# A change to a kernel

A Trainium2 kernel in Tile. Each change is traced through the code before it is run; then its result is given, and at the end why.

## The inputs

From the reference program:

~~~python
D_MODEL = 1024
BATCH = 1
SEQ = 256
DEPTH = 2
GRID_W = 64
CTX_LEN = 256
EPS = 1e-6
NEG_INF = -1e30
POOL_GROUPS = 4
POOL_GROUP_DIM = 128
POOL_DIM = POOL_GROUPS * POOL_GROUP_DIM
POOL_WINDOWS = (2, 4, 8, 16)
HEAD_DIM = 64
N_HEADS = 8
N_KV_HEADS = 2
GQA_GROUP = N_HEADS // N_KV_HEADS
Q_DIM = N_HEADS * HEAD_DIM
KV_DIM = N_KV_HEADS * HEAD_DIM
AB_IN_DIM = POOL_DIM + Q_DIM + 2 * KV_DIM
AB_OUT_DIM = POOL_DIM + Q_DIM
WINDOW = 128
BLOCK = 128
ROPE_THETA = 10000.0
GDN_HEADS = 8
GDN_HEAD_DIM = 128
GDN_DIM = GDN_HEADS * GDN_HEAD_DIM
CONV_K = 5
CHUNK = 64
GDN_IN_DIM = 4 * GDN_DIM + 4 * GDN_HEADS
D_FF = 2816
N_EXPERTS = 8
TOP_K = 2
D_EXPERT = 3584
kernel_name = 'hybrid_pool_swa_gdn_moe_dit'
_drawn_inputs = setup_inputs
def setup_inputs(seed: int = 0) -> dict:
    key = jax.random.key(seed)
    ks = jax.random.split(key, 40)
    f32 = jnp.float32
    D = D_MODEL
    def nrm(i, shape, scale):
        return jax.random.normal(ks[i], shape, f32) * scale
    def gain(i, n):
        return 1.0 + 0.05 * jax.random.normal(ks[i], (n,), f32)
    dt = jnp.exp(jax.random.uniform(ks[27], (2, GDN_HEADS), f32, minval=math.log(1e-3), maxval=math.log(1e-1)))
    dt_bias = dt + jnp.log(-jnp.expm1(-dt))
    return {
        'x': nrm(0, (BATCH, SEQ, D), 1.0),
        'c': nrm(1, (BATCH, D), 1.0),
        'ctx': nrm(2, (BATCH, CTX_LEN, D), 1.0),
        'c_ctx': nrm(3, (D,), 1.0),
        'l0_mod_w': nrm(4, (D, 6 * D), 0.5 * D ** -0.5),
        'l0_mod_b': nrm(5, (6 * D,), 0.02),
        'l0_mix_pre': gain(6, D),
        'l0_mix_post': gain(7, D),
        'l0_ffn_pre': gain(8, D),
        'l0_ffn_post': gain(9, D),
        'l0_w_in': nrm(10, (D, AB_IN_DIM), D ** -0.5),
        'l0_pool_w': nrm(11, (POOL_GROUPS, POOL_GROUP_DIM, POOL_GROUP_DIM), POOL_GROUP_DIM ** -0.5),
        'l0_pool_scale': gain(12, POOL_DIM),
        'l0_sinks': nrm(13, (N_HEADS,), 0.5),
        'l0_w_out': nrm(14, (AB_OUT_DIM, D), AB_OUT_DIM ** -0.5),
        'l0_ffn_w1': nrm(15, (D, D_FF), D ** -0.5),
        'l0_ffn_w3': nrm(16, (D, D_FF), D ** -0.5),
        'l0_ffn_w2': nrm(17, (D_FF, D), D_FF ** -0.5),
        'l1_mod_w': nrm(18, (D, 6 * D), 0.5 * D ** -0.5),
        'l1_mod_b': nrm(19, (6 * D,), 0.02),
        'l1_mix_pre': gain(20, D),
        'l1_mix_post': gain(21, D),
        'l1_ffn_pre': gain(22, D),
        'l1_ffn_post': gain(23, D),
        'l1_w_in': nrm(24, (D, GDN_IN_DIM), D ** -0.5),
        'l1_conv_w': nrm(25, (CONV_K, 3 * GDN_DIM), CONV_K ** -0.5),
        'l1_a_log': jnp.log(jax.random.uniform(ks[26], (2, GDN_HEADS), f32, minval=1.0, maxval=16.0)),
        'l1_dt_bias': dt_bias,
        'l1_out_norm': gain(28, GDN_HEAD_DIM),
        'l1_w_out': nrm(29, (GDN_DIM, D), GDN_DIM ** -0.5),
        'l1_router': nrm(30, (D, N_EXPERTS), D ** -0.5),
        'l1_moe_w1': nrm(31, (N_EXPERTS, D, D_EXPERT), D ** -0.5),
        'l1_moe_w3': nrm(32, (N_EXPERTS, D, D_EXPERT), D ** -0.5),
        'l1_moe_w2': nrm(33, (N_EXPERTS, D_EXPERT, D), D_EXPERT ** -0.5),
    }
def setup_inputs(seed=0):
    import zlib
    import numpy as np
    out = dict(_drawn_inputs(seed))
    spreads = {}
    factors = {'l0_sinks': 8.0, 'l1_mix_post': 2.87, 'l1_ffn_post': 4.36, 'l1_out_norm': 2.668}
    for name, (base, spread) in spreads.items():
        noise = np.random.default_rng([zlib.crc32(name.encode()), seed]).standard_normal(out[name].shape)
        drawn = base * np.exp(spread * noise) if base else spread * noise
        out[name] = jnp.asarray(drawn.astype(out[name].dtype))
    for name, factor in factors.items():
        out[name] = (out[name] * factor).astype(out[name].dtype)
    return out
~~~

## The kernel

This version passes the check below. Parts that the changes do not touch are left out, as marked.

~~~python
import math
from contextlib import ExitStack
import numpy as np
import concourse.bass as bass
import concourse.tile as tile
from concourse import mybir
from concourse._compat import with_exitstack
F32 = mybir.dt.float32
F32R = mybir.dt.float32r
I32 = mybir.dt.int32
AF = mybir.ActivationFunctionType
OP = mybir.AluOpType
AX = mybir.AxisListType
P = 128
D = 1024
KD = D // P
SEQ = 256
CTX = 256
T = SEQ + CTX
EPS = 1e-6
FFB = 22
NE = 8
FE = 3584
NCH = FE // 512
HD = 128
# ... lines 26 to 32 stand in the diff
    parts = {}
    parts["ident"] = np.eye(P)
    sel = np.zeros((P, 2, P))
    for r in range(2):
        sel[p % 32 == r, r, :] = 1.0
    parts["sel"] = sel.reshape(P, -1)
    parts["tri"] = (p[:, None] <= p[None, :]).astype(float)
    parts["trir"] = (p[:, None] >= p[None, :]).astype(float)
    parts["tris"] = (p[:, None] < p[None, :]).astype(float)
    parts["iota"] = np.broadcast_to(p[None, :], (P, P)).astype(float)
    parts["m16"] = ((p[:, None] % 32) // 16 == np.arange(32)[None, :] // 16).astype(float)
    parts["expand"] = np.repeat((p[:, None] // 16 == np.arange(8)[None, :]).astype(float), 16, 1)
    parts["m64"] = ((p[:, None] // 64 == p[None, :] // 64) & (p[:, None] // 16 != p[None, :] // 16)).astype(float)
    parts["id16"] = (p[:, None] % 16 == np.arange(16)[None, :]).astype(float)
    parts["ew"] = np.broadcast_to(np.arange(NE, 0, -1.0)[None, :], (P, NE))
    cols, at = [], 0
    for name, a in parts.items():
# ... lines 50 to 52 left out
        cols.append(a)
    return np.concatenate(cols, 1)
def _mixer_constants():
    half = 32
    inv = np.float32(10000.0) ** (-np.arange(0, half, 2, dtype=np.float32) / np.float32(half))
# ... lines 58 to 61 left out
    for p in range(P):
        d = p % 64
        f = d % 16
        ang = pos[d // 32] * inv[f]
# ... lines 66 to 72 left out
    for g, w in enumerate((2, 4, 8, 16)):
# ... lines 74 to 81 left out
def _layout(i):
# ... lines 83 to 85 left out
    o["ctx"] = a["ctx"][0]
    o["cT"] = np.stack([a["c"][0].reshape(KD, P).T, a["c_ctx"].reshape(KD, P).T], -1)
    for l in ("l0", "l1"):
        o[l + "_mod"] = a[l + "_mod_w"].reshape(2, 4, P, 12, 512).transpose(3, 0, 2, 1, 4).reshape(12, 2, P, 2048)
        o[l + "_modb"] = a[l + "_mod_b"].reshape(12, 512)
        o[l + "_pre"] = np.stack([a[l + "_mix_pre"].reshape(KD, P).T, a[l + "_ffn_pre"].reshape(KD, P).T], 1)
# ... lines 92 to 97 left out
    o["pool_s"] = a["l0_pool_scale"].reshape(4, P).T
# ... lines 99 to 105 left out
    blocks, taps = [], []
    for h0 in range(0, NH, 2):
        for c in (1, 2, 0, 3):
            for h in (h0, h0 + 1):
                at = c * NH * HD + h * HD
                blocks.append(w[:, at:at + HD].reshape(KD, P, HD).transpose(1, 0, 2))
                if c < 3:
                    taps.append(a["l1_conv_w"][:, at:at + HD].T)
    o["w_qkvz"] = np.stack(blocks, 0).reshape(4, 4, 2, P, 1024).transpose(0, 1, 3, 2, 4).reshape(4, 4, P, 2048)
# ... lines 115 to 118 left out
    o["out_norm"] = a["l1_out_norm"].reshape(HD, 1)
# ... lines 120 to 123 left out
    o["moe2"] = a["l1_moe_w2"].reshape(NE, NCH, 2, 2, P, D).transpose(0, 1, 2, 4, 3, 5).reshape(NE, NCH, 2, P, 2048)
    o["w_out1"] = a["l1_w_out"].reshape(4, 2, P, D).transpose(0, 2, 1, 3).reshape(4, P, 2048)
    return {k: np.ascontiguousarray(v) for k, v in o.items()}
class Ctx:
    pass
@with_exitstack
def trunk(ctx, tc, I, out, dbg=None, stop=None):
    nc = tc.nc
    dbg = dbg or {}
# ... lines 133 to 140 stand in the diff
    def psA():
        return pa.tile([P, 512], F32, tag="A", name="psA")
    def psB():
        return pb.tile([P, 512], F32, tag="B", name="psB")
    def f(ap):
        return ap.bitcast(F32)
    def dump(name, ap):
        if name in dbg:
            nc.sync.dma_start(dbg[name], ap)
# ... lines 150 to 154 left out
        at, n = _CONST_COLS[name]
# ... lines 156 to 161 left out
    for l in ("l0", "l1"):
# ... lines 163 to 166 left out
    for l in ("l0", "l1"):
        colm_ = cp.tile([P, 6, KD, 2], F32, name=f"colm_{l}")
        colm[l] = colm_
    def load(src, pool=None):
        t = (pool or rawp).tile([P, 2048], F32, tag="raw", name="raw")
        nc.sync.dma_start(t, src)
        return t
    def split_w(src, n=1024):
        hi = wp.tile([P, n], F32R, tag="whi", name="whi")
        lo = wp.tile([P, n], F32R, tag="wlo", name="wlo")
        S.activation(hi, src, AF.Copy)
        V.tensor_sub(lo, src, f(hi))
        return hi, lo
    def mm3(ps, ah, al, bh, bl, start, stop):
        TE.matmul(ps, ah, bh, start=start, stop=False)
        TE.matmul(ps, ah, bl, start=False, stop=False)
        TE.matmul(ps, al, bh, start=False, stop=stop)
# ... lines 184 to 186 left out
    S.activation(ce, cT, AF.Exp, scale=-1.0)
    V.tensor_scalar(ce, ce, 1.0, None, op0=OP.add)
# ... lines 189 to 192 left out
    def rstd_of(ss, n, scale):
        r = sp.tile([P, n], F32, tag=f"rstd{n}", name="rstd")
        S.activation(r, ss, AF.Ln, bias=eps, scale=scale)
        S.activation(r, r, AF.Exp, scale=-0.5)
        return r
    def prenorm_row(x_, w2):
        ss = sp.tile([P, 2], F32, tag="ss2", name="ss2")
        xn = []
        for i in range(2):
            xn_ = w2()
            S.activation(xn_, x_[:, i * 512:(i + 1) * 512], AF.Square, accum_out=ss[:, i:i + 1])
            xn.append(xn_)
        st = sp.tile([P, 1], F32, tag="ss", name="ss")
        V.tensor_add(st, ss[:, 0:1], ss[:, 1:2])
        r = rstd_of(st, 1, 1.0 / D)
        for i in range(2):
            V.tensor_scalar(xn[i], x_[:, i * 512:(i + 1) * 512], r, None, op0=OP.mult)
        return xn
    def to_hT(xns, streams, ab, hh, hl, w2, c0=0, keep=None):
        A, B = ab
        n = len(xns) * P
        for k in range(KD):
            ps = psA()
            for t, xn in enumerate(xns):
                TE.transpose(ps[:, t * P:(t + 1) * P], xn[k // 4][:, (k % 4) * P:(k % 4 + 1) * P], ident)
            hf = keep[:, k, :] if keep is not None else w2()[:, :n]
            for r, t0, nt in streams:
                cols = slice(t0 * P, (t0 + nt) * P)
                S.activation(hf[:, cols], ps[:, cols], AF.Identity, bias=B[:, k, r:r + 1], scale=A[:, k, r:r + 1])
            V.tensor_copy(hh[k][:, c0:c0 + n], hf)
            V.tensor_sub(hl[k][:, c0:c0 + n], hf, f(hh[k][:, c0:c0 + n]))
    def post_residual(x_, halves, grow, w2):
        ss = sp.tile([P, 2], F32, tag="ss2", name="ss2")
        tmps = []
        for i, ps in enumerate(halves):
            tmp = w2()
            S.activation(tmp, ps, AF.Square, accum_out=ss[:, i:i + 1])
            tmps.append(tmp)
        st = sp.tile([P, 1], F32, tag="ss", name="ss")
        V.tensor_add(st, ss[:, 0:1], ss[:, 1:2])
        r = rstd_of(st, 1, 1.0 / D)
        for i, ps in enumerate(halves):
            tmp = tmps[i]
            V.scalar_tensor_tensor(tmp, ps, r, grow[i], op0=OP.mult, op1=OP.mult)
# ... lines 237 to 239 left out
    for t in range(2):
        x_ = cp.tile([P, D], F32, name=f"x{t}")
        xt.append(x_)
    hp = ctx.enter_context(tc.tile_pool(name="hp", bufs=2))
    bts = []
    for i in range(2):
        bt_ = cp.tile([P, 512], F32, name=f"bt{i}")
        G.memset(bt_, 0.0)
        bts.append(bt_)
    glast = cp.tile([P, D], F32, name="glast")
    def hT_tiles(n=T):
        hi, lo = [], []
        for i in range(2):
            a_ = hp.tile([P, KD // 2, n], F32R, tag="hh", name="hh")
            b_ = hp.tile([P, KD // 2, n], F32R, tag="hl", name="hl")
# ... lines 255 to 258 left out
    wkp = wk.enter_context(tc.tile_pool(name="wkp", bufs=NW))
    gq = wk.enter_context(tc.tile_pool(name="gq", bufs=2))
    l0 = ExitStack()
# ... lines 262 to 270 left out
    def w2():
        return wkp.tile([P, 512], F32, tag="w2", name="w2")
    def mod_chunk(l, j):
        vec, half = j // 2, j % 2
        raws = [load(I[l + "_mod"][j, s]) for s in range(2)]
        bt = bts[j % 2]
        nc.gpsimd.dma_start(bt[0:2, :], I[l + "_modb"][j:j + 1, :].to_broadcast([2, 512]))
        ps = psB()
        for k in range(KD):
            g = k % 4
            TE.matmul(ps[32 * g:32 * g + 32, :], cs[:, k, :], raws[k // 4][:, g * 512:(g + 1) * 512],
                      start=k < 4, stop=k >= 4, tile_position=(0, 32 * g))
        pt = w2()
        V.tensor_add(pt, ps, bt)
        if vec in (2, 5):
            post = w2()
            src = I[l + "_post"][vec // 3:vec // 3 + 1, half * 512:(half + 1) * 512]
            nc.gpsimd.dma_start(post, src.to_broadcast([P, 512]))
            for r in range(2 if l == "l0" else 1):
                key = (l, vec, r)
                dst = glast[:, half * 512:(half + 1) * 512] if key == ("l1", 5, 0) else w2()
                rows.setdefault(key, []).append(dst)
                ps2 = psB()
                TE.matmul(ps2, sel[:, r, :], pt, start=True, stop=True)
                V.tensor_mul(dst, ps2, post)
        else:
            ps2 = psB()
            for b in range(4):
                TE.transpose(ps2[:, b * P:(b + 1) * P], pt[:, b * P:(b + 1) * P], ident)
            v = ps2.rearrange("p (b j q) -> p b q j", b=4, j=4)[:, :, 0:2, :]
            V.tensor_reduce(colm[l][:, vec, half * 4:(half + 1) * 4, :], v, axis=AX.X, op=OP.add)
            if half == 1 and vec in (1, 4):
                A = cp.tile([P, KD, 2], F32, name=f"A_{l}{vec}")
                pre_b = pre[l][:, vec // 3, :, None].to_broadcast([P, KD, 2])
                V.scalar_tensor_tensor(A, colm[l][:, vec], 1.0, pre_b, op0=OP.add, op1=OP.mult)
                AB[l, vec // 3] = (A, colm[l][:, vec - 1])
    hh, hl = hT_tiles()
    with ExitStack() as mx:
# ... lines 309 to 327 left out
        qT = []
# ... lines 329 to 347 left out
                nx = mp.tile([P, 2, 272], F32, tag="us", name="us", bufs=2)
# ... lines 349 to 367 left out
        for s in range(5):
            raw = load(I["w_in"][s])
            for b in range(2):
                blk = 2 * s + b
                wh, wl = split_w(raw[:, b * 1024:(b + 1) * 1024])
# ... lines 373 to 380 left out
                elif blk == 8:
                    kT = rope(ps)
                else:
# ... lines 384 to 389 left out
                    for t2 in range(2):
                        vr = w2()
# ... lines 392 to 402 left out
        def attend(qt, kv):
# ... lines 404 to 435 left out
            for kt in range(nt):
# ... lines 437 to 442 left out
                else:
                    S.activation(pT, ps, AF.Copy)
                TE.matmul(pv, vrow[2 * (k0 // P + kt) + kv], pT, start=kt == 0, stop=kt == nt - 1)
            for hf_ in range(2):
                rr = slice(64 * hf_, 64 * hf_ + 64)
                src = pv[rr, :].rearrange("p (a b q) -> p a b q", a=2, b=2)[:, :, hf_, :]
                for a in range(2):
                    dh = ch[4 + 2 * kv + a][rr, qt * P:(qt + 1) * P]
                    S.activation(dh, src[:, a, :], AF.Copy)
                    V.tensor_sub(cl[4 + 2 * kv + a][rr, qt * P:(qt + 1) * P], src[:, a, :], f(dh))
        mods = [("l0", j) for j in (4, 5, 6, 7, 8, 9)]
        for qt in range(4):
            for kv in range(2):
# ... lines 456 to 458 left out
                if mods:
                    mod_chunk(*mods.pop(0))
        ys = {}
        for n in range(2):
            for t in range(4):
                ys[t, n] = psA() if n == 0 else psB()
            for s in range(2):
                raw = load(I["w_out"][n, s])
                for q in range(2):
                    wh, wl = split_w(raw[:, q * 1024:(q + 1) * 1024])
                    for kk in range(2):
                        k = 4 * s + 2 * q + kk
                        c = slice(kk * 512, (kk + 1) * 512)
                        for t in range(4):
                            tt = slice(t * P, (t + 1) * P)
                            mm3(ys[t, n], ch[k][:, tt], cl[k][:, tt], wh[:, c], wl[:, c], k == 0, k == KD - 1)
        for t in (2, 3, 0, 1):
            post_residual(xt[t], [ys[t, 0], ys[t, 1]], rows["l0", 2, 0 if t < 2 else 1], w2)
    for t in range(4):
        dump(f"xa{t}", xt[t])
    with ExitStack() as fx:
        fp = fx.enter_context(tc.tile_pool(name="fp", bufs=1))
# ... lines 481 to 484 left out
        to_hT([xns[t] for t in range(4)], [(0, 0, 2), (1, 2, 2)], AB["l0", 1], fh, fl, w2)
        gT = [[], []]
        mods = [("l0", 10), ("l0", 11)] + [("l1", j) for j in (0, 1, 2, 3, 6, 7, 8, 9)]
        for fb in range(FFB):
            raw = load(I["ffn13"][fb])
            ps = []
            for i in range(2):
                wh, wl = split_w(raw[:, i * 1024:(i + 1) * 1024])
                p_ = psA()
                for k in range(KD):
                    c = slice(k * P, (k + 1) * P)
                    mm3(p_, wh[:, c], wl[:, c], fh[k][:, :], fl[k][:, :], k == 0, k == KD - 1)
                ps.append(p_)
            sg = fp.tile([P, T], F32, tag="sg", name="sg", bufs=2)
            S.activation(sg, ps[0], AF.Silu)
            for half in range(2):
                if fb % 2 == 0:
                    gT[half].append(w2())
                hs = slice(half * SEQ, (half + 1) * SEQ)
                V.tensor_mul(gT[half][-1][:, (fb % 2) * SEQ:(fb % 2 + 1) * SEQ], sg[:, hs], ps[1][:, hs])
            if mods and fb % 2 == 1:
                mod_chunk(*mods.pop(0))
    def ffn_down(half):
        acc = {}
        for t in range(2):
            for n in range(2):
                acc[t, n] = psA()
        for s in range(FFB // 2):
# ... lines 513 to 515 left out
            S.activation(gh, gT[half][s], AF.Copy)
            V.tensor_sub(gl, gT[half][s], f(gh))
            for q in range(2):
                fb = 2 * s + q
                wh, wl = split_w(raw[:, q * 1024:(q + 1) * 1024])
                for t in range(2):
                    for n in range(2):
                        tt = slice(q * SEQ + t * P, q * SEQ + (t + 1) * P)
                        c = slice(n * 512, (n + 1) * 512)
                        mm3(acc[t, n], gh[:, tt], gl[:, tt], wh[:, c], wl[:, c], fb == 0, fb == FFB - 1)
            yield
        for t in range(2):
            post_residual(xt[2 * half + t], [acc[t, 0], acc[t, 1]], rows["l0", 5, half], w2)
    def stream_hT(half, ps_of):
        xns = [prenorm_row(xt[2 * half + t], w2) for t in range(2)]
        A, B = AB["l1", 0]
        hi = hp.tile([P, KD, SEQ], F32R, tag="hh", name="jh")
        lo = hp.tile([P, KD, SEQ], F32R, tag="hl", name="jl")
        for k2 in range(KD // 2):
            ps = ps_of()
            hf = w2()
            for j in range(2):
                k = 2 * k2 + j
                for t in range(2):
                    TE.transpose(ps[:, (2 * j + t) * P:(2 * j + t + 1) * P],
                                 xns[t][k // 4][:, (k % 4) * P:(k % 4 + 1) * P], ident)
                c = slice(j * SEQ, (j + 1) * SEQ)
                S.activation(hf[:, c], ps[:, c], AF.Identity, bias=B[:, k, half:half + 1], scale=A[:, k, half:half + 1])
            hs = hi[:, 2 * k2:2 * k2 + 2, :].rearrange("p k t -> p (k t)")
            S.activation(hs, hf, AF.Copy)
            V.tensor_sub(lo[:, 2 * k2:2 * k2 + 2, :].rearrange("p k t -> p (k t)"), hf, f(hs))
        return hi, lo
    for _ in ffn_down(1):
        pass
    hid = {1: stream_hT(1, psB)}
    l0.close()
# ... lines 552 to 562 stand in the diff
    nc.gpsimd.dma_start(alog.rearrange("p d t h -> p (d t h)"), I["a_log"].to_broadcast([P, 16]))
    dtb = lp.tile([P, 2, NH], F32, name="dtb")
    nc.gpsimd.dma_start(dtb.rearrange("p d h -> p (d h)"), I["dt_bias"].to_broadcast([P, 16]))
    onorm = lp.tile([P, 1], F32, name="onorm")
    nc.gpsimd.dma_start(onorm, I["out_norm"])
    V.tensor_scalar(onorm, onorm, 0.5, None, op0=OP.mult)
    mhalf = lp.tile([P, 16], F32, name="mhalf")
    V.memset(mhalf, -0.5)
    ones = lp.tile([P, P], F32, name="ones")
    V.memset(ones, 1.0)
    S.activation(alog, alog, AF.Exp)
    raw = rawp.tile([P, 2048], F32, tag="raw", name="raw")
    nc.sync.dma_start(raw[:, :256], I["w_ab"])
    abh = lp.tile([P, 256], F32R, name="abh")
    abl = lp.tile([P, 256], F32R, name="abl")
    S.activation(abh, raw[:, :256], AF.Copy)
# ... lines 579 to 583 left out
    def col(i):
        return slice(i * P, (i + 1) * P)
    def decays(half):
        jh, jl = hid[half]
        ps = psB()
        for k in range(KD):
            c = slice(k * 32, (k + 1) * 32)
            mm3(ps[0:32, 0:SEQ], abh[:, c], abl[:, c], jh[:, k, :], jl[:, k, :], k == 0, k == KD - 1)
        abT = w2()
        S.activation(abT[0:32, 0:SEQ], ps[0:32, 0:SEQ], AF.Copy)
        ps = psB()
        for t in range(2):
            TE.transpose(ps[:, t * 32:(t + 1) * 32], abT[0:32, col(t)], ident[0:32, 0:32])
        ab_ps = ps[:, 0:64].rearrange("p (t d c h) -> p d c t h", t=2, d=2, c=2)
        def small(name):
            return lp.tile([P, 2, 2, NH], F32, name=f"{name}{half}")
        ab2 = lp.tile([P, 2, 2, 2, NH], F32, tag="ab2", name="ab2")
        for d in range(2):
            V.tensor_add(ab2[:, d, 0], ab_ps[:, d, 0], dtb[:, d, None, :].to_broadcast([P, 2, NH]))
            V.tensor_copy(ab2[:, d, 1], ab_ps[:, d, 1])
        sgn = lp.tile([P, 2, 2, 2, NH], F32, tag="sgn", name="sgn")
        fl5 = lambda ap: ap.rearrange("p d c t h -> p (d c t h)")
        V.scalar_tensor_tensor(fl5(sgn), fl5(ab2), -1.0, fl5(ab2), op0=OP.mult, op1=OP.max)
        S.activation(sgn, sgn, AF.Exp, scale=-1.0)
        S.activation(sgn, sgn, AF.Ln, bias=1.0)
        gg = lp.tile([P, 2, 2, NH], F32, tag="gg", name="gg")
        lnb = lp.tile([P, 2, 2, NH], F32, tag="lnb", name="lnb")
        for d in range(2):
            V.scalar_tensor_tensor(gg[:, d], ab2[:, d, 0], 0.0, sgn[:, d, 0], op0=OP.max, op1=OP.add)
            V.scalar_tensor_tensor(lnb[:, d], ab2[:, d, 1], 0.0, sgn[:, d, 1], op0=OP.min, op1=OP.subtract)
            V.scalar_tensor_tensor(gg[:, d], gg[:, d], -1.0, alog[:, d].to_broadcast([P, 2, NH]),
                                   op0=OP.mult, op1=OP.mult)
        ps = psB()
# ... lines 617 to 620 left out
        g = Ctx()
        g.gam, g.nlb, g.cd, g.eg, g.neg_eg, g.bed = (small(n) for n in ("gam", "nlb", "cd", "eg", "neg_eg", "bed"))
        tot = lp.tile([P, 2, 2, NH], F32, tag="tot", name="tot")
# ... lines 624 to 627 left out
        V.tensor_scalar(g.neg_eg, g.eg, -1.0, None, op0=OP.mult)
        V.tensor_sub(g.nlb, g.gam, lnb)
        V.tensor_sub(g.bed, tot, g.nlb)
        S.activation(g.bed, g.bed, AF.Exp)
        return g
    def blocks(p_, c, half, ps_of):
        jh, jl = hid[half]
        raw = load(I["w_qkvz"][p_, c])
        ps = ps_of()
        for h in range(2):
            wh, wl = split_w(raw[:, h * 1024:(h + 1) * 1024])
# ... lines 639 to 648 stand in the diff
            S.activation(o[:, s], ps[:, s], AF.Copy, scale=convw[:, blk, 2:3])
            for j in (0, 1, 3, 4):
                sh = j - 2
# ... lines 652 to 667 stand in the diff
        G.tensor_tensor(ss, ss, mhalf[:, 0:4], op=OP.pow)
        V.tensor_tensor(dst.rearrange("p (t c) -> p t c", t=4), ps.rearrange("p (t c) -> p t c", t=4),
                        ss[:, :, None].to_broadcast([P, 4, HD]), op=OP.mult)
    def turned(src, ps_of):
        ps = ps_of()
        for i in range(4):
            TE.transpose(ps[:, col(i)], src[:, col(i)], ident)
# ... lines 675 to 699 stand in the diff
            TE.matmul(ps[:, col(i)], lhsT(i), rhs(i), start=True, stop=True)
        return ps
    def ht(h, t):
        return col(2 * h + t)
    dh = lambda ap: ap.rearrange("p (d s) -> p d s", d=2)
    def scores(u):
        g = decay[u.half]
        h0 = 2 * u.p
        u.P, u.QK = [], []
        for t in range(2):
            e = w2()
            ps = psB()
            for i in range(4):
                d, h = i // 2, i % 2
                TE.transpose(ps[:, col(i)], g.gam[:, d, t, h0 + h:h0 + h + 1].to_broadcast([P, P]), ident)
            for i in range(4):
# ... lines 716 to 726 stand in the diff
                    s = slice(256 * d, 256 * d + 256)
                    G.affine_select(dst[:, s].rearrange("p (h i) -> p h i", h=2),
                                    e[:, s].rearrange("p (h i) -> p h i", h=2), pattern=[[0, 2], [sg, P]],
                                    compare_op=op, fill=0.0, base=0, channel_multiplier=-sg)
# ... lines 731 to 741 stand in the diff
        N = 2 * n
        Pc = w2()[:, :N * 32].rearrange("p (n d h c) -> p n d h c", d=2, h=2, c=32)
        Pcf = Pc.rearrange("p n d h c -> p (n d h) c")
        for j, u in enumerate(us):
            for t in range(2):
                for q in range(4):
                    r = slice(32 * q, 32 * q + 32)
                    V.tensor_copy(Pcf[r, 8 * j + 4 * t:8 * j + 4 * t + 4, :],
                                  u.P[t][r, :].rearrange("p (s i) -> p s i", s=4)[:, :, 32 * q:32 * q + 32])
        V.tensor_mul(Pcf, Pcf, m16[:, None, :].to_broadcast([P, N, 32]))
        X = w2()
        Y = w2()
        half = lambda a, i: a[:, i * 256:i * 256 + N * 16].rearrange("p (n d s) -> p n d s", d=2, s=32)
        flat = lambda a, i: a[:, i * 256:i * 256 + N * 16].rearrange("p (n c) -> p n c", c=16)
        sh = lambda a, i: a[:, i * 256:i * 256 + N * 16].rearrange("p (n d h c) -> p n d h c", d=2, h=2, c=16)
        V.tensor_add(sh(X, 1)[:, :, 0, :, ::-1], Pc[:, :, 0, :, 0:16], Pc[:, :, 0, :, 16:32])
        V.tensor_add(sh(X, 0)[:, :, 1], Pc[:, :, 1, :, 0:16], Pc[:, :, 1, :, 16:32])
        V.stream_shuffle(half(X, 0)[:, :, 0], half(X, 1)[:, :, 0], rev16)
        V.tensor_copy(flat(Y, 0), id16[:, None, :].to_broadcast([P, N, 16]))
        Pd, Yc, Bc = flat(X, 0), flat(Y, 0), flat(Y, 1)
        for s in range(15):
            m = s + 1
# ... lines 764 to 775 stand in the diff
            G.tensor_tensor(Ye[:, d * 256:d * 256 + 256].rearrange("p (s b c) -> p s b c", s=2, b=8), src,
# ... lines 777 to 795 stand in the diff
        a, b = slice(0, 64), slice(64, 128)
        s4 = lambda ap: ap.rearrange("p (s i) -> p s i", s=4)
# ... lines 798 to 803 stand in the diff
            TE.matmul(ps[o, i * P:i * P + 64], Pt[r, i, o], s4(X2)[r, i, r], start=True, stop=True)
# ... lines 805 to 824 stand in the diff
            tt = (step, 1 - step)
            tile_ = lambda i: (i % 2, tt[i // 2])
            if st is None:
# ... lines 828 to 851 stand in the diff
                    src = ps5[:, 256 * d:256 * d + 256]
                    if step == 0:
                        S.activation(ot, src, AF.Copy)
                    else:
                        V.tensor_add(ot, ot, src)
                    for h in range(2):
                        V.scalar_tensor_tensor(ot[:, col(h)], ps4[:, col(2 * d + h)], g.eg[:, d, tt[d], h0 + h:h0 + h + 1],
                                               ot[:, col(h)], op0=OP.mult, op1=OP.add)
            if not last:
                ps3 = mm_heads(lambda i: u.kr[:, ht(*tile_(i))], lambda i: vs[:, col(i)])
                sn = w2()
                if st is None:
                    S.activation(sn, ps3, AF.Copy)
                else:
                    for i in range(4):
                        h, t = tile_(i)
# ... lines 868 to 924 stand in the diff
            acc[t, n] = psA()
    for s in range(4):
        raw = load(I["w_out1"][s])
        for q in range(2):
            k = 2 * s + q
            wh, wl = split_w(raw[:, q * 1024:(q + 1) * 1024])
# ... lines 931 to 937 stand in the diff
        dump(f"xc{t}", xt[t])
    l1.close()
    if stop == "l1":
        return
    wk.close()
    mo = ctx.enter_context(tc.tile_pool(name="mo", bufs=1))
    rw2 = ctx.enter_context(tc.tile_pool(name="rw2", bufs=2))
    tm = ctx.enter_context(tc.tile_pool(name="tm", bufs=4))
# ... lines 946 to 949 left out
    A1, B1 = AB["l1", 1]
# ... lines 951 to 953 left out
    for t in range(2):
        xn = prenorm_row(xt[t], m2)
        xns.append(xn)
        for i in range(2):
            s = slice(i * 512, (i + 1) * 512)
            S.activation(xnh[:, t, s], xn[i], AF.Copy)
            V.tensor_sub(xnl[:, t, s], xn[i], f(xnh[:, t, s]))
    lg_ps = psB()
    for k in range(KD):
        ps = psA()
        for t in range(2):
            TE.transpose(ps[:, col(t)], xns[t][k // 4][:, (k % 4) * P:(k % 4 + 1) * P], ident)
        hf = mo.tile([P, SEQ], F32, tag="hf", name="hf", bufs=2)
        S.activation(hf, ps[:, :SEQ], AF.Identity, bias=B1[:, k, 0:1], scale=A1[:, k, 0:1])
# ... lines 968 to 970 left out
    ps = psB()
# ... lines 972 to 975 left out
    ewb = C("ew")[:, None, :].to_broadcast([P, 2, NE])
    ohs, vals = [], []
    cur = lg
    for r in range(2):
        v_ = mo.tile([P, 2], F32, name=f"v{r}")
        V.tensor_reduce(v_, cur, axis=AX.X, op=OP.max)
        eq = mo.tile([P, 2, NE], F32, name=f"eq{r}")
        V.tensor_tensor(eq, cur, v_[:, :, None].to_broadcast([P, 2, NE]), op=OP.is_equal)
        V.tensor_mul(eq, eq, ewb)
        w_ = mo.tile([P, 2], F32, name=f"w{r}")
        V.tensor_reduce(w_, eq, axis=AX.X, op=OP.max)
        V.tensor_tensor(eq, eq, w_[:, :, None].to_broadcast([P, 2, NE]), op=OP.is_equal)
        ohs.append(eq)
        vals.append(v_)
        if r == 0:
            nx = mo.tile([P, 2, NE], F32, name="lg2")
            keep = mo.tile([P, 2, NE], F32, name="keep")
            V.tensor_scalar(keep, eq, -1.0, 1.0, op0=OP.mult, op1=OP.add)
            V.tensor_mul(nx, lg, keep)
            V.scalar_tensor_tensor(nx, eq, -3e38, nx, op0=OP.mult, op1=OP.add)
# ... lines 996 to 1000 left out
    V.tensor_scalar(g1, e2, 1.0, None, op0=OP.add)
# ... lines 1002 to 1006 left out
    V.tensor_mul(comb, ohs[0], g1[:, :, None].to_broadcast([P, 2, NE]))
    V.tensor_mul(ohs[1], ohs[1], e2[:, :, None].to_broadcast([P, 2, NE]))
# ... lines 1009 to 1011 left out
    ps = psB()
# ... lines 1013 to 1018 left out
    V.scalar_tensor_tensor(pos, picked, -4096.0, ps[:, 0:2 * NE].rearrange("p (t e) -> p t e", t=2),
                           op0=OP.mult, op1=OP.add)
    V.tensor_scalar(pos, pos, 4096.0, None, op0=OP.add)
    most = mo.tile([P, 1], F32, name="most")
    V.tensor_reduce(most, ps[:, 2 * NE:3 * NE], axis=AX.X, op=OP.max)
# ... lines 1024 to 1028 left out
    for t in range(2):
        y_ = mo.tile([P, D], F32, name=f"yacc{t}")
        G.memset(y_, 0.0)
        yacc.append(y_)
    iota = C("iota")
    def route(cols, base):
        n = len(cols)
        oh = mo.tile([P, 2, 2, P], F32R, tag="oh", name="oh", bufs=2)
        width = P if base else CAP
        if n < 2 or width < P:
            V.tensor_scalar(oh.rearrange("p t e s -> p (t e s)"), cst[:, 0:4 * P], 0.0, None, op0=OP.mult)
        for i, c in enumerate(cols):
            for t in range(2):
                V.tensor_scalar(oh[:, t, i, :width], iota[:, :width], float(base), c(pos, t), op0=OP.add, op1=OP.is_equal)
        xh = hp.tile([P, KD, 2, P], F32R, tag="hh", name="xh")
        xl = hp.tile([P, KD, 2, P], F32R, tag="hl", name="xl")
        for k in range(KD):
            ps = psB()
# ... lines 1047 to 1050 left out
            hf = mo.tile([P, SEQ], F32, tag="hf", name="hf", bufs=2)
# ... lines 1052 to 1055 left out
        ps = psB()
# ... lines 1057 to 1066 left out
    def expert(w, i, routed, gain):
        xh, xl, oT = routed
        y = [psB(), psB()]
        for c in range(NCH):
            h1, h3 = psA(), psA()
            for kh in range(2):
                raw1 = slab(w("moe1", c, kh))
                raw3 = slab(w("moe3", c, kh))
                for q in range(2):
                    for raw_, ps in ((raw1, h1), (raw3, h3)):
                        wh, wl = split_w(raw_[:, q * 1024:(q + 1) * 1024])
# ... lines 1078 to 1091 left out
            for fh_ in range(2):
                raw_ = slab(w("moe2", c, fh_))
                for q in range(2):
                    b = 2 * fh_ + q
                    wh, wl = split_w(raw_[:, q * 1024:(q + 1) * 1024])
# ... lines 1097 to 1100 left out
        yh_ = mo.tile([P, D], F32R, tag="yh", name="yh_", bufs=1)
        yl_ = mo.tile([P, D], F32R, tag="yl", name="yl_", bufs=1)
# ... lines 1103 to 1115 left out
    for p_ in range(NE // 2):
# ... lines 1117 to 1146 left out
~~~

## The check

Each version is built for the chip and then run in the instruction-level simulator with its race detector on. The run must end, and the outputs must be finite and agree with the reference within bounds. A version can fail by a data race, a semaphore race, a deadlock, NaN or inf, wrong values, a read of memory that it has not written, or a refusal by the build. The simulator fills memory that was never written with NaN and refuses most reads of bytes that still belong to an earlier tile. Tile gives a tile its slot at its first write; tiles of one tag take their slots in the order in which the code first writes them, while other ready work may be reordered; a deadlock over slots is found when the kernel is built. The race detector takes semaphore waits and drains, with what follows from them, as order. Queue order serves between TensorE's matmuls and transposes, except in the row-tile case below; on another engine it does not order a compute instruction's write after an earlier compute instruction's read, whatever the distance. It also counts as data races, when nothing orders them, two engines on one PSUM bank and 32-partition quadrant, reads included; two matmuls from different row tiles of one tiling mode into one bank and quadrant; and two Pool instructions in which different Q7 cores both read or both write the same 16 partitions, the cores being counted from each operand's start partition. A wait on an engine's compute instruction covers its earlier compute instructions. Most reads of SBUF or PSUM bytes last written under another tensor's name are refused, padding included.

## Change 1, to the kernel above

~~~diff
--- before.py
+++ after.py
@@ -26,7 +26,8 @@
 NH = 8
 BIG = 1e30
 CAP = 128
-NW = 28
+NW = 32
+NU = 11
 _CONST_COLS = {}
 def _constants():
     p = np.arange(P)
@@ -133,8 +134,8 @@
     V, S, G, TE = nc.vector, nc.scalar, nc.gpsimd, nc.tensor
     PSUM = bass.MemoryType.PSUM
     cp = ctx.enter_context(tc.tile_pool(name="cp", bufs=1))
-    rawp = ctx.enter_context(tc.tile_pool(name="rawp", bufs=4))
-    wp = ctx.enter_context(tc.tile_pool(name="wp", bufs=4))
+    rawp = ctx.enter_context(tc.tile_pool(name="rawp", bufs=3))
+    wp = ctx.enter_context(tc.tile_pool(name="wp", bufs=3))
     sp = ctx.enter_context(tc.tile_pool(name="sp", bufs=4))
     pa = ctx.enter_context(tc.tile_pool(name="pa", bufs=4, space=PSUM))
     pb = ctx.enter_context(tc.tile_pool(name="pb", bufs=4, space=PSUM))
@@ -552,11 +553,24 @@
     if stop == "l0":
         return
     down = ffn_down(0)
-    def fill(n):
-        for _ in range(n):
-            next(down, None)
+    def weave(main, steps, *others):
+        done = [0] * len(others)
+        for i, _ in enumerate(main):
+            for j, (g_, n) in enumerate(others):
+                while done[j] * steps < n * (i + 1):
+                    done[j] += 1
+                    next(g_, None)
+                    yield
+            yield
+    def run(*gens):
+        for g_ in gens:
+            for _ in g_:
+                pass
     l1 = ExitStack()
     lp = l1.enter_context(tc.tile_pool(name="lp", bufs=1))
+    up = l1.enter_context(tc.tile_pool(name="up", bufs=NU))
+    def u2():
+        return up.tile([P, 512], F32, tag="u2", name="u2")
     convw = lp.tile([P, 24, 5], F32, name="convw")
     nc.gpsimd.dma_start(convw, I["conv"])
     alog = lp.tile([P, 2, 1, NH], F32, name="alog")
@@ -639,10 +653,11 @@
             for k in range(KD):
                 s = slice(k * P, (k + 1) * P)
                 mm3(ps[:, h * SEQ:(h + 1) * SEQ], wh[:, s], wl[:, s], jh[:, k, :], jl[:, k, :], k == 0, k == KD - 1)
-        return ps
+            yield ps
     def conv_rows(p_, c, half, ps_of):
-        ps = blocks(p_, c, half, ps_of)
-        o = w2()
+        for ps in blocks(p_, c, half, ps_of):
+            yield
+        o = u2()
         for h in range(2):
             s = slice(h * SEQ, (h + 1) * SEQ)
             blk = 6 * p_ + 2 * c + h
@@ -652,16 +667,17 @@
                 a, b = h * SEQ + max(0, -sh), (h + 1) * SEQ - max(0, sh)
                 V.scalar_tensor_tensor(o[:, a:b], ps[:, a + sh:b + sh], convw[:, blk, j:j + 1], o[:, a:b],
                                        op0=OP.mult, op1=OP.add)
-        th = w2()
+            yield
+        th = u2()
         S.activation(th, o, AF.Tanh, scale=0.5)
         V.scalar_tensor_tensor(o, th, 1.0, o, op0=OP.add, op1=OP.mult)
         ps = ps_of()
         for i in range(4):
             TE.transpose(ps[:, col(i)], o[:, col(i)], ident)
-        return ps
+        yield ps
     def unit_rows(ps, dst, scale):
         ss = sp.tile([P, 4], F32, tag="ss4", name="ss4")
-        sq = w2()
+        sq = u2()
         S.activation(sq, ps, AF.Square)
         V.tensor_reduce(ss, sq.rearrange("p (t c) -> p t c", t=4), axis=AX.X, op=OP.add)
         V.tensor_scalar(ss, ss, 4.0 * EPS, scale, op0=OP.add, op1=OP.mult)
@@ -675,25 +691,38 @@
         dst = w2()
         S.activation(dst, ps, AF.Copy)
         return dst
-    def project(p_, half, ps_of):
-        u = Ctx()
-        u.p, u.half = p_, half
-        u.kr = w2()
-        unit_rows(conv_rows(p_, 0, half, ps_of), u.kr, 1.0)
-        u.kT = turned(u.kr, ps_of)
-        ps = conv_rows(p_, 1, half, ps_of)
-        u.vr = w2()
-        S.activation(u.vr, ps, AF.Copy, scale=0.5)
+    def project(us, half, ps_of):
+        for u in us:
+            for ps in conv_rows(u.p, 0, half, ps_of):
+                yield
+            u.kr = w2()
+            unit_rows(ps, u.kr, 1.0)
+            yield
+            u.kT = turned(u.kr, ps_of)
+            yield
+        for u in us:
+            for ps in conv_rows(u.p, 1, half, ps_of):
+                yield
+            u.vr = w2()
+            S.activation(u.vr, ps, AF.Copy, scale=0.5)
+            yield
+            if half == 0:
+                for ps in conv_rows(u.p, 2, half, ps_of):
+                    yield
+                q_ = u2()
+                unit_rows(ps, q_, float(HD))
+                yield
+                u.qT = turned(q_, ps_of)
+                yield
         if half == 0:
-            q_ = w2()
-            unit_rows(conv_rows(p_, 2, half, ps_of), q_, float(HD))
-            u.qT = turned(q_, ps_of)
-            ps = blocks(p_, 3, half, ps_of)
-            th = w2()
-            S.activation(th, ps, AF.Tanh, scale=0.5)
-            u.gate = w2()
-            V.scalar_tensor_tensor(u.gate, th, 1.0, ps, op0=OP.add, op1=OP.mult)
-        return u
+            for u in us:
+                for ps in blocks(u.p, 3, half, ps_of):
+                    yield
+                th = u2()
+                S.activation(th, ps, AF.Tanh, scale=0.5)
+                u.gate = w2()
+                V.scalar_tensor_tensor(u.gate, th, 1.0, ps, op0=OP.add, op1=OP.mult)
+                yield
     def mm_heads(lhsT, rhs):
         ps = psB()
         for i in range(4):
@@ -716,11 +745,6 @@
                 d, h = i // 2, i % 2
                 S.activation(e[:, col(i)], ps[:, col(i)], AF.Relu, bias=g.nlb[:, d, t, h0 + h:h0 + h + 1], scale=-1.0)
             S.activation(e, e, AF.Exp, scale=-1.0)
-            kk = psB()
-            for h in range(2):
-                TE.matmul(kk[:, col(h)], u.kT[:, ht(h, t)], u.kT[:, ht(h, t)], start=True, stop=True)
-                if u.half == 0:
-                    TE.matmul(kk[:, col(2 + h)], u.kT[:, ht(h, t)], u.qT[:, ht(h, t)], start=True, stop=True)
             def masked(dst, op):
                 for d in range(2):
                     sg = 1 - 2 * d
@@ -731,11 +755,22 @@
             if u.half == 0:
                 qk = w2()
                 masked(qk, OP.is_ge)
-                V.tensor_mul(dh(qk), dh(qk), kk[:, None, 256:512].to_broadcast([P, 2, 256]))
                 u.QK.append(qk)
             masked(e, OP.is_gt)
+            u.P.append(e)
+            yield
+            kk = psB()
+            for h in range(2):
+                TE.matmul(kk[:, col(h)], u.kT[:, ht(h, t)], u.kT[:, ht(h, t)], start=True, stop=True)
             V.tensor_mul(dh(e), dh(e), kk[:, None, 0:256].to_broadcast([P, 2, 256]))
-            u.P.append(e)
+            yield
+    def read_scores(u):
+        for t in range(2):
+            kk = psB()
+            for h in range(2):
+                TE.matmul(kk[:, col(h)], u.kT[:, ht(h, t)], u.qT[:, ht(h, t)], start=True, stop=True)
+            V.tensor_mul(dh(u.QK[t]), dh(u.QK[t]), kk[:, None, 0:256].to_broadcast([P, 2, 256]))
+            yield
     rev16 = [16 * (i // 16) + 15 - i % 16 for i in range(32)]
     def eliminate(us):
         n = 4 * len(us)
@@ -764,12 +799,14 @@
             V.stream_shuffle(Bc[:, :, 0:m], Yc[:, :, 0:m], [16 * (i // 16) + s for i in range(32)])
             V.tensor_mul(Bc[:, :, 0:m], Bc[:, :, 0:m], Pd[:, :, s:s + 1].to_broadcast([P, N, m]))
             V.tensor_sub(Yc[:, :, 0:m], Yc[:, :, 0:m], Bc[:, :, 0:m])
+            if s % 3 == 2:
+                yield
         V.stream_shuffle(half(Y, 1)[:, :, 0], half(Y, 0)[:, :, 0], rev16)
         for j, u in enumerate(us):
             u.Y = [(sh(Y, 1)[:, 2 * j + t, 0], sh(Y, 0)[:, 2 * j + t, 1]) for t in range(2)]
     def inverse(u, t):
         Pt = u.P[t].rearrange("p (s i) -> p s i", s=4)
-        Ye = w2()
+        Ye = u2()
         for d in range(2):
             src = u.Y[t][d]
             src = (src[:, :, ::-1] if d == 0 else src)[:, :, None, :].to_broadcast([P, 2, 8, 16])
@@ -777,19 +814,23 @@
                             expand[:, None, :, :].to_broadcast([P, 2, 8, 16]), op=OP.mult)
         Po = w2()
         G.tensor_tensor(Po.rearrange("p (s i) -> p s i", s=4), Pt, m64[:, None, :].to_broadcast([P, 4, P]), op=OP.mult)
+        yield
         ps = psB()
         for i in range(4):
             TE.transpose(ps[:, col(i)], Ye[:, col(i)], ident)
-        X = w2()
+        X = u2()
         S.activation(X, ps, AF.Copy)
+        yield
         ps = mm_heads(lambda i: Po[:, col(i)], lambda i: X[:, col(i)])
         Gs = X
         S.activation(Gs, ps, AF.Copy)
         H = Ye
         for it in range(3):
+            yield
             ps = mm_heads(lambda i: Gs[:, col(i)], lambda i: H[:, col(i)])
-            H = Po if it % 2 == 0 else w2()
+            H = Po if it % 2 == 0 else u2()
             V.tensor_sub(H, Ye, ps)
+        yield
         ps = psB()
         for i in range(4):
             TE.transpose(ps[:, col(i)], H[:, col(i)], ident)
@@ -798,6 +839,7 @@
         X2 = Gs
         S.activation(s4(X2)[a, 0:2, 0:64], s4(ps)[a, 0:2, 0:64], AF.Copy)
         S.activation(s4(X2)[b, 2:4, 64:128], s4(ps)[b, 2:4, 64:128], AF.Copy)
+        yield
         ps = psB()
         for i in range(4):
             r, o = (a, b) if i < 2 else (b, a)
@@ -805,20 +847,22 @@
         G2 = Ye
         S.activation(s4(G2)[b, 0:2, 0:64], s4(ps)[b, 0:2, 0:64], AF.Copy, scale=-1.0)
         S.activation(s4(G2)[a, 2:4, 0:64], s4(ps)[a, 2:4, 0:64], AF.Copy, scale=-1.0)
+        yield
         ps = psB()
         for i in range(4):
             r, o = (a, b) if i < 2 else (b, a)
             TE.matmul(ps[r, i * P:i * P + 64], G2[o, i * P:i * P + 64], s4(H)[o, i, o], start=True, stop=True)
         V.tensor_copy(s4(H)[a, 0:2, b], s4(ps)[a, 0:2, 0:64])
         V.tensor_copy(s4(H)[b, 2:4, a], s4(ps)[b, 2:4, 0:64])
-        return H
+        u.T[t] = H
+        yield
     state = {}
     def scan(u):
         g = decay[u.half]
         h0 = 2 * u.p
         lat = u.half == 0
         st = state.get(u.p)
-        Ti = [inverse(u, t) for t in range(2)]
+        Ti = u.T
         if lat:
             u.o = [w2() for _ in range(2)]
         for step in range(2):
@@ -828,24 +872,27 @@
                 rv = lambda i: u.vr[:, ht(*tile_(i))]
             else:
                 ps = mm_heads(lambda i: u.kT[:, ht(*tile_(i))], lambda i: st[:, col(i)])
-                r = w2()
+                r = u2()
                 for i in range(4):
                     h, t = tile_(i)
                     V.scalar_tensor_tensor(r[:, col(i)], ps[:, col(i)], g.neg_eg[:, i // 2, t, h0 + h:h0 + h + 1],
                                            u.vr[:, ht(h, t)], op0=OP.mult, op1=OP.add)
                 rv = lambda i: r[:, col(i)]
+                yield
             ps = mm_heads(lambda i: Ti[tile_(i)[1]][:, col(i)], rv)
             last = lat and step == 1
             if not last:
-                vs = w2()
+                vs = u2()
                 for d in range(2):
                     s = slice(256 * d, 256 * d + 256)
                     V.tensor_tensor(vs[:, s].rearrange("p (h c) -> p h c", h=2), ps[:, s].rearrange("p (h c) -> p h c", h=2),
                                     g.bed[:, d, tt[d], h0:h0 + 2, None].to_broadcast([P, 2, HD]), op=OP.mult)
+            yield
             if lat:
-                y = w2()
+                y = u2()
                 S.activation(y, ps, AF.Copy)
                 ps4 = mm_heads(lambda i: u.qT[:, ht(*tile_(i))], lambda i: st[:, col(i)])
+                yield
                 ps5 = mm_heads(lambda i: u.QK[tt[i // 2]][:, col(i)], lambda i: y[:, col(i)])
                 for d in range(2):
                     ot = u.o[tt[d]][:, 0:256]
@@ -868,57 +915,86 @@
                         V.scalar_tensor_tensor(sn[:, col(i)], st[:, col(i)], g.cd[:, i // 2, t, h0 + h:h0 + h + 1],
                                                ps3[:, col(i)], op0=OP.mult, op1=OP.add)
                 st = sn
+            yield
         state[u.p] = st
-    yh = lp.tile([P, KD, SEQ], F32R, name="yh")
-    yl = lp.tile([P, KD, SEQ], F32R, name="yl")
+    yhl = []
     def gated(u):
         ss = sp.tile([P, 4], F32, tag="ss4", name="ss4")
-        sq = w2()
+        sq = u2()
         for t in range(2):
             S.activation(sq[:, t * 256:t * 256 + 256], u.o[t][:, 0:256], AF.Square)
         V.tensor_reduce(ss, sq.rearrange("p (t c) -> p t c", t=4), axis=AX.X, op=OP.add)
         V.tensor_scalar(ss, ss, 1.0 / HD, EPS, op0=OP.mult, op1=OP.add)
         G.tensor_tensor(ss, ss, mhalf[:, 0:4], op=OP.pow)
-        on = w2()
+        if not yhl:
+            yhl.append(hp.tile([P, KD, SEQ], F32R, tag="hh", name="yh"))
+            yhl.append(hp.tile([P, KD, SEQ], F32R, tag="hl", name="yl"))
+        yh, yl = yhl
+        yield
+        on = u2()
         ps = psB()
         for t in range(2):
             for h in range(2):
                 i = 2 * t + h
                 S.activation(on[:, col(i)], u.o[t][:, col(h)], AF.Copy, scale=ss[:, i:i + 1])
                 TE.transpose(ps[:, ht(h, t)], on[:, col(i)], ident)
-        y = w2()
+        y = u2()
         V.scalar_tensor_tensor(y, ps, onorm, u.gate, op0=OP.mult, op1=OP.mult)
         hs = yh[:, 2 * u.p:2 * u.p + 2, :].rearrange("p k t -> p (k t)")
         S.activation(hs, y, AF.Copy)
         V.tensor_sub(yl[:, 2 * u.p:2 * u.p + 2, :].rearrange("p k t -> p (k t)"), y, f(hs))
+        yield
+    def chain(us):
+        for u in us:
+            yield from scores(u)
+        yield from eliminate(us)
+        a, b = us
+        def inv(u):
+            u.T = {}
+            for _ in zip(inverse(u, 0), inverse(u, 1)):
+                yield
+        def rest(u):
+            if u.half == 0:
+                yield from read_scores(u)
+            yield from scan(u)
+            if u.half == 0:
+                yield from gated(u)
+        yield from inv(a)
+        r = rest(a)
+        yield from weave(inv(b), 9, (r, 9))
+        yield from r
+        yield from rest(b)
+    def quad(i, half):
+        us = []
+        for p_ in (2 * i, 2 * i + 1):
+            u = Ctx()
+            u.p, u.half = p_, half
+            us.append(u)
+        return us
+    def prepare():
+        yield from down
+        hid[0] = stream_hT(0, psA)
+        yield
+        decay[0] = decays(0)
+        yield
+    def gates():
+        for m in (4, 5, 10, 11):
+            mod_chunk("l1", m)
+            yield
     decay = {1: decays(1)}
-    us = []
-    for p_ in range(4):
-        us.append(project(p_, 1, psB))
-        fill(1)
-        scores(us[-1])
-        if p_ % 2:
-            eliminate(us[-2:])
-            fill(1)
-            for u in us[-2:]:
-                scan(u)
-                fill(1)
-    fill(99)
-    hid[0] = stream_hT(0, psA)
+    q0, q1 = quad(0, 1), quad(1, 1)
+    run(weave(project(q0, 1, psB), 20, (down, 2)))
+    run(weave(chain(q0), 40, (project(q1, 1, psB), 26), (down, 4)))
+    prep = prepare()
+    run(weave(chain(q1), 30, (prep, 8)), prep)
     for t in range(4):
         dump(f"xb{t}", xt[t])
-    decay[0] = decays(0)
-    us = []
-    mods = [("l1", j) for j in (4, 5, 10, 11)]
-    for p_ in range(4):
-        us.append(project(p_, 0, psA))
-        scores(us[-1])
-        if p_ % 2:
-            eliminate(us[-2:])
-            for u in us[-2:]:
-                scan(u)
-                gated(u)
-                mod_chunk(*mods.pop(0))
+    l0, l1_ = quad(0, 0), quad(1, 0)
+    run(project(l0, 0, psA))
+    second = project(l1_, 0, psA)
+    run(weave(chain(l0), 50, (second, 60)), second)
+    gt = gates()
+    run(weave(chain(l1_), 50, (gt, 4)), gt)
     acc = {}
     for t in range(2):
         for n in range(2):
@@ -931,7 +1007,7 @@
             for t in range(2):
                 for n in range(2):
                     c = slice(n * 512, (n + 1) * 512)
-                    mm3(acc[t, n], yh[:, k, col(t)], yl[:, k, col(t)], wh[:, c], wl[:, c], k == 0, k == KD - 1)
+                    mm3(acc[t, n], yhl[0][:, k, col(t)], yhl[1][:, k, col(t)], wh[:, c], wl[:, c], k == 0, k == KD - 1)
     for t in range(2):
         post_residual(xt[t], [acc[t, 0], acc[t, 1]], rows["l1", 2, 0], w2)
     for t in range(2):
~~~

### Trace

1. Hunks in order.
- Constants: `NW` goes from 28 to 32 and `NU = 11` is new.
- Pools: `rawp` and `wp` go from 4 to 3 bufs.
- `fill` goes. `weave`, `run` and the pool `up` (tag u2, [P,512] F32, 11 slots) arrive.
- `blocks`, `conv_rows`, `project`, `scores`, `eliminate`, `inverse`, `scan` and `gated` become generators. Some w2 temporaries become u2.
- The q·k product moves to `read_scores`.
- `yh`/`yl` move from `lp` to `hp` tags hh/hl.
- The driver interleaves chains, projections, `down`, `prepare` and `gates`. The output projection reads `yhl`.

2. Space in the L1 phase: w2 +8 KiB, raw −8, whi/wlo −8, yh/yl −16, u2 +22. The net is −2 KiB per partition, so the build is not short of space. The MoE phase drops by 16 KiB.

3. Does every woven generator finish? A half-1 `project` yields, per unit, 5 (`conv_rows`: 2 blocks, 2 heads, 1 end) +1+1 = 7 in the first loop and 5+1 = 6 in the second, which makes 26 for two units. `chain(q0)` yields: scores 8, `eliminate` 5 (s = 2, 5, 8, 11, 14), `inv(a)` 9, inner weave 9+9, `rest(b)` 5, so 45. The weave needs 40 steps for 26 calls, so `project(q1, ...)` completes. `down` gives 6 of its 11 yields before `prepare`, which is also drained by `run(..., prep)`. `second` and `gt` are likewise drained. No tile is left unwritten.

4. Does `zip(inverse(u, 0), inverse(u, 1))` lose an ending? Each inverse yields 9 times, and `u.T[t] = H` stands before the ninth yield. Both entries exist.

5. hp slots: `jh` of half 1 was last read by `project(q1)` and `jh` of half 0 is live. `yh` is first written in the first `gated`, when two hh slots suffice. All four pairs `2*u.p` are written before the output projection.

6. PSUM tag B, half 0. `second` uses psA. The chain holds `ps` or `ps4` across a yield. At most `ps4`, `ps5`, `ps3` and one more are live, which is four.

7. u2 peak around inner stage 5 in half 0: Ye 2, X 2, H 2, `vs`, `y`, plus `o` and one temporary of `second`. That is 10 of 11.

8. w2 in half 1. Entering `chain(q0)`: 9 gT tiles, 2 rows, 6 of q0 = 17. Near the inner weave: gT 6, rows 2, q0 6, P of b 2, T/Po 4, Y 1, state 2, new q1 tiles about 5 = 28. This fits in 32.

9. w2 in half 0. Base: `state` 4. Each unit of `l0` has kr, kT, vr, qT, gate: 10. `scores` writes `e` and `qk` for two t and two units: 8. That is 22. `eliminate` adds up to 3, and `second` has made 2 to 4 tiles. At outer i = 12: 14+8+X,Y+4 = 28, which fits.

10. `second` in detail, with w2 first writes by call number: kr 6, kT 7, kr 13, kT 14, vr 20, qT 27, vr 33, qT 40, gates 43 and 46. After outer index i it has had ceil(1.2(i+1)) calls.
- i = 20: 26 calls, 5 tiles. The chain has 14+8+Y+Po 2 = 25. Total 30.
- i = 22: 28 calls, 6 tiles. P of a is dead; the chain has 14+2+4+Y+T(a) 2+Po(b) 2 = 25. Total 31. Y dies once Ye of b is built.

11. The inner `weave(inv(b), 9, (r, 9))` makes stage k of `inv(b)` precede call k of `rest(a)`, whose yield has index 22+2(k−1). Calls 1 and 2 are `read_scores`, 3 is `r`, 4 is `vs`, and 5 is `y` and `ps4`. Call 6 is `ps5`, the writes of both `u.o`, then `ps3` and `sn = w2()`. Before call 6, i = 31 has passed, so `second` has had ceil(38.4) = 39 calls and owns 7 tiles.

12. Live w2 tiles entering call 6: state 4; units 10; P of b 2 (read again in stage 8, `Pt[r, i, o]`); QK 4; T(a) 2; Po/H(b) 2. That is 24, plus 7 = 31. Call 6 first writes `u.o[0]`, `u.o[1]` and `sn`. Code order would need 34 slots.

13. Can other ready work free enough? `ps3` reads `u.kr` for the last time, because step 1 has `last` true. It needs only `vs` and a PSUM slot (`ps4`, `ps5`, `ps3` make three). So `kr` of a is released and its slot serves `u.o[1]`. That corrects the count of step 12: the live set is then 30+2 = 32, with `sn` the 33rd tile.

14. What else could free a slot for `sn`? The old `st` is freed only after `sn` is written, since `scalar_tensor_tensor(sn[...], st[...])` reads it. kT, vr, qT, QK and T of a are read in scan step 1, which starts with `mm_heads(... st ...)` where `st = sn`. The gate of a is read in `gated`. The tiles of b and of `second` and the other states are read later still. P of b is freed by inverse stage 8. Stage 7 may run ahead in the fourth bank, but frees no w2.

15. Can stage 8 overtake? Its `psB()` comes in code after that of call 7 (stage 7, call 7, stage 8). Call 7's tag-B tile is first written by the matmul on `st = sn`. Tiles of one tag are first written in code order, so stage 8 cannot get its tile. `sn` needs a w2 slot, P(b) holds one until stage 8, stage 8 stands behind call 7 in tag B, and call 7 needs `sn`: a cycle.

16. Could hidden lines alter this? Lines 764 to 775 and 828 are shown closely enough by the hunks. An extra persistent w2 tile would only worsen it, and no printed object among the 32 is dead.

17. Weighing: space, generator ends, hp, PSUM and u2 counts all close. The w2 count exceeds 32 in `chain(l0)` woven with `second` at 60 calls per 50. It depends on slot order rather than timing. The forecast is a deadlock over slots found at the build.

Verdict before the run: it deadlocks (chance of passing: 12 in 100).

### Result

The version deadlocked.

~~~text
DeadlockException: Deadlock detected!
Tile w2_7973 (needed by I-7974, InstTensorScalarPtr from kernel.py::915) is waiting for a slot of tag 'w2' (without tag= or offset=, a tile's tag is its name) of pool 'wkp' (bufs=32); all of that tag's slots are held by w2_5411, w2_5664, w2_6297, w2_6394, w2_6490, w2_6570, w2_6583, w2_6663, w2_6756, w2_6836, w2_6929, w2_6992, w2_7055, w2_7068, w2_7153, w2_7175, w2_7186, w2_7191, w2_7208, w2_7241, w2_7252, w2_7359, w2_7372, w2_7455, w2_7460, w2_7507, w2_7680, w2_7685, w2_7690, w2_7804, w2_7805, w2_7816.
Tile raw_8492 (needed by I-8493, InstDMACopy from kernel.py::173) is waiting for a slot of tag 'raw' (without tag= or offset=, a tile's tag is its name) of pool 'rawp' (bufs=3); all of that tag's slots are held by raw_8335, raw_8337, raw_8490.
If the tiles on a line above must be live at the same time, raise bufs= for their tag or give some of them another tag.
  line 1219, in kernel: with tile.TileContext(nc) as tc:
~~~

## Trying a fix

Steps 11 to 15 found this. `w2_7973`, needed by I-7974 at line 915, is the `sn` of call 6; the message lists 32 holders in the 32 slots of `w2`: 25 tiles of the chain and 7 of `second`, let in by 60 calls per 50. The repair must leave `second` at most 5.

~~~diff
--- before.py
+++ after.py
@@ -993,5 +993,5 @@
     run(project(l0, 0, psA))
     second = project(l1_, 0, psA)
-    run(weave(chain(l0), 50, (second, 60)), second)
+    run(weave(chain(l0), 50, (second, 40)), second)
     gt = gates()
     run(weave(chain(l1_), 50, (gt, 4)), gt)
~~~

After index 31 `second` has had ceil(25.6) = 26 calls and owns 5 tiles, because `qT` comes with call 27. Call 6 then needs 24+5+3 = 32 slots even in code order. Afterwards `kr` and the old `st` are dead, so the sixth tile makes 31. The trailing `second` still drains the rest. Tag u2 stays near 10 of 11, and the `gates` phase needs about 29 w2 slots. The remaining risk is a race or value fault that the deadlock hid. Chance of passing: 82 in 100.

The patched version passed the check.

The run confirms that the build finds slots and that no fault hid behind the deadlock; the patched version was not run on a chip. The patch cures the fault, for the check. "at most 5" is too strict: six would fit, since `kr` is released before `sn`. Given up is a little of the interleaving: by the end of the chain `second` has had 44 of its 46 calls, where 60 calls per 50 steps would have given it all of them. `NW = 33` would likely do too.

## Why change 1 failed

The rule is the stated slot order: a w2 tile takes its slot at its first write, and tiles of one tag are first written in code order. A full tag therefore deadlocks when each holder's last use stands behind the waiting write, directly or through another tag's order. Before the change no projection ran inside `eliminate`, `scan` or `gated`: within a half, `project`, `scores`, `eliminate`, `scan` and `gated` ran one after another as whole calls, with only whole steps of `down` or a `mod_chunk` between them.

On a chip. The build stops while the instructions are being ordered, so no program exists and nothing reaches a chip.

The trace in hindsight. The forecast was right, and steps 11 to 15 decided it.

Step 3 is false in "`down` gives 6 of its 11 yields". The mains overrun their step counts: 26 yields against 20 give 3 calls, and 45 against 40 give 5, so 8 are taken.

Step 8 inherits this. "9 gT tiles" should be 8, making 16, and "gT 6" should be 5, making 27. Neither touches the half-0 count.

The message settles the doubt of step 14, whether other ready work could free a slot: none did. The patched version changes only the calls per step of `second`, and it passed, so that count was what decided.

To carry over. When generators that allocate from one tag are interleaved, count live tiles at each first write, using the real call numbers of every partner, and check whether each holder's last reader stands behind the waiting tile through another tag's order. Count partner calls from the main generator's real yields, not from the step number given to `weave`.
